# A change to a kernel

A Trainium2 kernel in raw Bass. Each change is traced through the code before it is run; then its result is given, and at the end why.

## The inputs

From the reference program:

~~~python
D_MODEL = 1024
BATCH = 1
SEQ = 256
DEPTH = 1
MEM_LEN = 256
ROPE_THETA = 500000.0
EPS = 1e-6
NEG = -1e30
Q_BLOCK = 128
N_BRANCH = 3
BRANCH_WIDTH = 512
A_HEADS = 8
A_HEAD_DIM = 64
A_ROT = A_HEAD_DIM // 4
IDX_HEADS = 8
IDX_DIM = 64
IDX_ROT = IDX_DIM // 4
TOPK_MAX = 256
B_HEADS = 8
B_NOPE = 64
B_ROPE = 32
B_VDIM = 64
B_QK = B_NOPE + B_ROPE
B_Q_RANK = 384
B_KV_RANK = 256
M_HEADS = 4
M_HEAD_DIM = 128
SPLITS = (
    A_HEADS * A_HEAD_DIM,
    A_HEADS * A_HEAD_DIM,
    A_HEADS * A_HEAD_DIM,
    IDX_HEADS * IDX_DIM,
    IDX_DIM,
    IDX_HEADS,
    BRANCH_WIDTH,
    B_Q_RANK,
    B_KV_RANK,
    B_ROPE,
    BRANCH_WIDTH,
    M_HEADS * M_HEAD_DIM,
    BRANCH_WIDTH,
    N_BRANCH * D_MODEL,
)
D_IN = (4 * A_HEADS * A_HEAD_DIM + IDX_DIM + IDX_HEADS + BRANCH_WIDTH
        + B_Q_RANK + B_KV_RANK + B_ROPE + BRANCH_WIDTH
        + M_HEADS * M_HEAD_DIM + BRANCH_WIDTH + N_BRANCH * D_MODEL)
CHUNK = 64
DA_HEADS = 4
DA_QK_DIM = D_MODEL // 16
def setup_inputs(seed=0):
    out = dict(first_inputs(seed))
    for name, value in second_inputs(seed + 1).items():
        if name != "x":
            out[name + "_2"] = value
    return out
def setup_inputs(seed=0):
    import zlib
    import numpy as np
    out = dict(_drawn_inputs(seed))
    spreads = {}
    factors = {'g_qn_a': 4.446,
     'g_kn_a': 7.616,
     'g_cq': 5.809,
     'g_ckv': 5.054,
     'g_qn_b': 5.232,
     'g_kn_b': 5.168,
     'g_mem': 8.0,
     'g_qn_m': 6.777,
     'g_kn_m': 7.871,
     'da_out_norm_2': 2.77,
     'norm_cross_2': 8.0,
     'norm_mem_2': 4.029,
     'cross_q_norm_2': 8.0,
     'cross_k_norm_2': 5.317,
     'b_group_2': 28.64,
     'b_expert_2': 29.377,
     'gla_out_norm_2': 4.15,
     'norm_ffn_2': 8.0}
    for name, (base, spread) in spreads.items():
        noise = np.random.default_rng([zlib.crc32(name.encode()), seed]).standard_normal(out[name].shape)
        drawn = base * np.exp(spread * noise) if base else spread * noise
        out[name] = __import__('jax').numpy.asarray(drawn.astype(out[name].dtype))
    for name, factor in factors.items():
        out[name] = (out[name] * factor).astype(out[name].dtype)
    return out
~~~

## The kernel

This version passes the check below. Parts that the changes do not touch are left out, as marked.

~~~python
import math
from contextlib import ExitStack
import numpy as np
import concourse.bass as bass
from concourse import mybir
F32 = mybir.dt.float32
I32 = mybir.dt.int32
BF16 = mybir.dt.bfloat16
U32 = mybir.dt.uint32
ALU = mybir.AluOpType
ACT = mybir.ActivationFunctionType
AX_X = mybir.AxisListType.X
P = 128
D = 1024
S = 256
TT = S // P
KD = D // P
# ... lines 18 to 39 left out
def two_block_layer(nc, A, out):
    ctx = ExitStack()
    with ctx:
        def sb(name, cols, dt=F32, parts=P):
            return ctx.enter_context(nc.sbuf_tensor(name, [parts, cols], dt))
# ... lines 45 to 47 left out
        PJ = sb("PJ", 2 * SLOT)
# ... lines 49 to 53 left out
        R3 = BIG2[:, 0:2048]
        IX = BIG2[:, 2048:2816]
        SEL = BIG2[:, 2816:3328]
        XT = BIG2[:, 3328:5376]
# ... lines 58 to 65 left out
        before = sb("before", P, BF16)
# ... lines 67 to 89 left out
        SMALL = sb("SMALL", 80)
# ... lines 91 to 96 left out
        X3, R1v, R3v = v2(X), v2(R1), v2(R3)
        ZTv = v2(ZT)
        XT3, R2T = kt(XT[:, :], KD), kt(R2[:, :], KD)
# ... lines 100 to 102 left out
        KNB = R3[:, 0:1024].rearrange("p (t h d) -> p t h d", t=TT, h=8)
        VB = R3[:, 1024:2048].rearrange("p (t h d) -> p t h d", t=TT, h=8)
# ... lines 105 to 112 left out
        DQ, DK, DV, GV, GG = (PJ[:, i * 1024:(i + 1) * 1024].rearrange("p (t n) -> p t n", t=TT) for i in range(5))
# ... lines 114 to 121 left out
        EL, EE, GQ, GK = (R3[:, i * 512:(i + 1) * 512] for i in range(4))
# ... lines 123 to 125 left out
        TH = [R3[:, h * 1024:(h + 1) * 1024] for h in range(2)]
# ... lines 127 to 143 left out
        R_gate, R_over = rt(424, TT, 32), rt(488, TT, 32)
        SELH = rt(552, TT, 16).bitcast(BF16)
        R_rs = SMALL[:, 76:78]
        X3T = kt(BIG2[:, 1280:3328], KD)
        M_xt = kt(R4[:, 512:1536], KD)
        M_o, M_gated, M_hid = GB[:, 0:1024], GB[:, 0:512], GB[:, 512:1024]
# ... lines 150 to 156 stand in the diff
        def quarters(T3):
            return [[T3[:, 4 * i:4 * i + 4, j * P:(j + 1) * P] for j in range(2)] for i in range(2)]
        spare = [R5[:, :], SQE[:, :], BIG2[:, 1280:5376], BIG1[:, 2048:6144]]
        OUT = v2(PJ)
        ACC = [ctx.enter_context(nc.psum_tensor(f"ACC{i}", [P, 1024], F32)) for i in range(2)]
        PAIR = [ctx.enter_context(nc.psum_tensor(f"PAIR{i}", [P, 1024], F32)) for i in range(2)]
# ... lines 163 to 206 left out
        x1_sums = sem("x1_sums")
# ... lines 208 to 266 left out
        chunks = [
            ("mk", 512, [(0, cols(A["w_mem_kv"][0], 0, 512))]),
            ("mv", 512, [(0, cols(A["w_mem_kv"][0], 512, 1024))]),
            ("cq", 384, [(0, cols(W1, IN_CQ, IN_CQ + 384))]),
            ("small", 360, [(0, cols(W1, IN_KI, IN_KI + 72)), (72, cols(W1, IN_CKV, IN_CKV + 288))]),
            ("qi", 512, [(0, cols(W1, 1536, 2048))]),
# ... lines 273 to 279 left out
            ("qm", 512, [(0, cols(W1, IN_QM, IN_QM + 512))]),
# ... lines 281 to 288 left out
        W2c = {"gr": (3072, 3088), "gqk": (1536, 2048), "dq": (0, 512), "dk": (512, 1024), "gv": (2048, 2560),
               "dv": (1024, 1536), "gg": (2560, 3072)}
# ... lines 291 to 297 left out
        w2_chunk("gr", "gqk", "dq", "dk", "gv")
        ckv_chunk(1)
        w2_chunk("gg", "dv")
# ... lines 301 to 311 left out
        landed_value, seen, user, slot_before = [], [0] * RING, [None] * (RING - 1) + [block_chunks[-1]], []
        for c, (name, _, parts) in enumerate(chunks):
            slot_before.append(user[slot_no[c]])
            user[slot_no[c]] = name
            seen[slot_no[c]] += 16 * len(parts)
            landed_value.append(seen[slot_no[c]])
        def slot_of(name):
            c = chunk_at[name]
            width = chunks[c][1]
            k = SLOT // width
            return slots[slot_no[c]][:, 0:k * width].rearrange("p (k n) -> p k n", k=k)
        acc_no, acc_uses, aux_no, aux_uses, last_job = {}, [0], {}, [0] * 4, {}
        def wait_full(eng, key):
            if key in acc_no:
                n = acc_no[key]
                eng.wait_ge(acc_full[n % 2], n // 2 + 1)
                return ACC[n % 2]
            b, n = aux_no[key]
            eng.wait_ge(aux_full[b], n + 1)
            return AUX[b]
        def wait_drained(eng, key):
            if key in acc_no:
                n = acc_no[key]
                eng.wait_ge(acc_free[n % 2], n // 2 + 1)
            else:
                b, n = aux_no[key]
                eng.wait_ge(aux_free[b], n + 1)
        def free_sem(key):
            return acc_free[acc_no[key] % 2] if key in acc_no else aux_free[aux_no[key][0]]
# ... lines 341 to 359 left out
        for t in range(TT):
            jobs["cq", t] = [PJ3[:, t, PJ_CQ + 128 * j:PJ_CQ + 128 * j + 128] for j in range(3)]
            jobs["ckv", t] = [PJ3[:, t, PJ_CKV + 128 * j:PJ_CKV + 128 * j + 128] for j in range(2)]
            jobs["qi", t] = [PJ3[:, t, PJ_QI + 128 * j:PJ_QI + 128 * j + 128] for j in range(4)]
# ... lines 364 to 369 left out
            jobs["qm", t] = [PJ3[:, t, PJ_QM + 128 * j:PJ_QM + 128 * j + 128] for j in range(4)]
            jobs["km", t] = [R1v[:, t, 128 * j:128 * j + 128] for j in range(4)]
            jobs["dq", t] = [DQ[:, t, 128 * j:128 * j + 128] for j in range(4)]
            jobs["dk", t] = [DK[:, t, 128 * j:128 * j + 128] for j in range(4)]
# ... lines 374 to 411 left out
        def _(pe):
# ... lines 413 to 429 left out
            def project(name, lhs, k=KD, a=0, width=512, key=None, between=None, after=None, ready=None):
                if name != "mk":
                    wait_chunk(name)
                bank, full = acc(key or name)
                w = slot_of(name)
                for t in range(TT):
                    if t and between:
                        between()
                    for i in range(k):
                        if name == "mk":
                            if i % 4 == 0:
                                wait_drained(pe, ("mem", t, i // 4))
                            if t == 0 and i in (0, 2):
                                pe.wait_ge(first_landed[i // 2], 16)
                            elif (t, i) == (0, 4):
                                wait_chunk(name)
                        if ready and t == 0:
                            ready(i)
                        mm = nc.tensor.matmul(bank[:, t * 512:t * 512 + width], lhs[:, i, t * P:(t + 1) * P],
                                              w[:, i, a:a + width], start=(i == 0), stop=(i == k - 1))
                        if (t, i) == (TT - 1, k - 1):
                            mm.then_inc(full, 1)
                        if after:
                            after(t * k + i + 1, TT * k)
                last_job[name] = key or name
            def project_t(name, rhs, tiles=4, m=P, after=None, k=KD, a=0, key=None):
                wait_chunk(name)
                bank, full = acc(key or name)
                w = slot_of(name)
                for j in range(tiles):
                    for i in range(k):
                        mm = nc.tensor.matmul(bank[0:m, j * S:(j + 1) * S], w[:, i, a + j * P:a + j * P + m],
                                              rhs[:, i, :], start=(i == 0), stop=(i == k - 1))
                        if (j, i) == (tiles - 1, k - 1):
                            mm.then_inc(full, 1)
                        if after:
                            after(j * k + i + 1, tiles * k)
                last_job[name] = key or name
            def project_rows(names, lhs, key, before=lambda t, h: None, by_half=False, order=range(KD), ready=lambda i: None):
                for t in range(TT):
                    for h in range(2):
# ... lines 471 to 476 left out
                        w = slot_of(names[h])
# ... lines 478 to 562 left out
            def project_blocks(name, src, T, sums, base=0, after=None, turned=False):
                c = block_chunks.index(name)
                wait_chunk(name)
                w = slot_of(name)
                w11, w12, w21, w22 = (w[:, 4 * j:4 * j + 4, 256 * i:256 * i + 256] for i in range(2) for j in range(2))
                x = quarters(src)
                products = [(w11, x[0][0], 0, 0), (w12, x[1][0], 0, 0), (S_a, T[:, 0], 1, 1), (S_b, T[:, 1], 2, 2),
                            (w21, T[:, 2], 3, 3), (w22, T[:, 3], 0, 4), (w12, x[1][1], 4, 0)]
                low, low_full = acc((name, "low"))
                n = 0
                for m, (left, right, w_sum, x_sum) in enumerate(products):
                    if m == 4:
                        high, high_full = acc((name, "high"))
                    bank = (low if m < 4 else high)[:, 256 * (m % 4):256 * (m % 4) + 256]
                    if w_sum:
                        pe.wait_ge(w_sums, 4 * c + w_sum)
                    if x_sum:
                        pe.wait_ge(sums, base + x_sum)
                    for j in range(2 if turned else 1):
                        for k in range(4):
                            if turned:
                                mm = nc.tensor.matmul(bank[:, j * P:(j + 1) * P], left[:, k, j * P:(j + 1) * P], right[:, k, :],
                                                      start=(k == 0), stop=(k == 3))
                            else:
                                mm = nc.tensor.matmul(bank, right[:, k, :], left[:, k, :], start=(k == 0), stop=(k == 3))
                            n += 1
                            last = k == 3 and (j == 1 or not turned)
                            if m == 6 and last:
                                mm.then_inc(high_full, 1)
                            elif m in (1, 3, 5) and last:
                                mm.then_inc(block_products, 1)
                            elif m == 4 and (j, k) == (0, 0):
                                mm.then_inc(low_full, 1)
                            if after:
                                after(n)
                acc_no[name] = acc_no[name, "high"]
                last_job[name] = name
            def spread(name, a, b, begin=0, ready=()):
                at = [a]
                def after(done, total):
                    if done == begin + 1:
                        for key in ready:
                            wait_drained(pe, key)
                    upto = a + (b - a) * max(done - begin, 0) // (total - begin)
# ... lines 607 to 609 left out
                return after
# ... lines 611 to 616 left out
            branches = {
                "A": (None, lambda j, h, d: PJ3[:, j, PJ_VA + P * h:PJ_VA + P * h + P], 1),
                "B": (plain_score(lambda t, h, i: QBT[0:96, 2 * h + i, t * P:(t + 1) * P],
                                  lambda h, i, nk: KBT[0:96, 2 * h + i, 0:nk]),
                      lambda j, h, d: R3[:, 1024 + 512 * j + P * h:1024 + 512 * j + P * h + P], 1),
                "M": (plain_score(lambda t, h, i: QMT[:, h, i * P:(i + 1) * P], lambda h, i, nk: KMT[:, h, :]),
                      lambda j, h, d: VM[:, j, P * h:P * h + P], 1),
                "DA": (None, lambda j, h, d: DV[:, j, P * h:P * h + P], 1),
# ... lines 625 to 633 left out
            def turn_rest(done, total):
                if done == 4:
# ... lines 636 to 640 left out
            project("mk", R2T, after=turn_rest)
            pe.wait_ge(gains_ready, 2)
            project_blocks("mv", R2T, T_x, mem_sums, after=lambda done: turn_rows("x0", 0) if done == 16 else None)
            wait_turned("x0")
            project("cq", XT3, width=384)
            project("small", XT3, width=360)
            def turn_latents(done):
                if done == 25:
# ... lines 649 to 652 left out
            project_blocks("qi", XT3, T_x, x0_sums, after=turn_latents)
# ... lines 654 to 656 left out
            project("uq", CQT, k=3, a=0, width=512, key="uq0")
            project("uq", CQT, k=3, a=512, width=256, key="uq1")
            project("ukv", CKVT, k=2, a=0, width=512, key="ukv0")
            project("ukv", CKVT, k=2, a=512, width=512, key="ukv1")
            pe.wait_ge(roped, 1)
            for t in range(TT):
                turn(t, ("qi", t))
                turn(2 + t, ("ki", t))
            project("qa", XT3)
            for t in range(TT):
                wait_drained(pe, ("qi", t))
# ... lines 668 to 676 left out
            project("ka", XT3, after=lambda done, total: dots(done - 1) if done <= 8 else None)
            project("va", XT3)
            project_t("za", XT3)
# ... lines 680 to 684 left out
            project_t("zb", XT3, after=spread("A", 0, 6, begin=7, ready=tiles + ["va"]))
            project_blocks("qm", XT3, T_x, x0_sums,
                           after=lambda done: attend("A", 5 + done // 5, 6 + done // 5) if done % 5 == 0 else None)
# ... lines 688 to 693 left out
            project_t("zm", XT3, after=spread("B", 0, 7, begin=5, ready=tiles))
            def end_b(done):
                if done in (8, 16, 24, 32):
                    attend("B", 6 + done // 8, 7 + done // 8)
                if done == 34:
                    pe.wait_ge(heads_normed, 5)
                    for t in range(TT):
                        turn(t, ("qm", t))
                        turn(2 + t, ("km", t))
                if done == 46:
                    for t in range(TT):
                        wait_drained(pe, ("qm", t))
                        wait_drained(pe, ("km", t))
                    pe.wait_ge(mv_scaled, 1)
                if done in (48, 54):
                    attend("M", (done - 48) // 6, (done - 48) // 6 + 1)
            def end_m(done):
                if done in (4, 13, 22, 31, 40):
                    attend("M", 2 + (done - 4) // 9, 3 + (done - 4) // 9)
            project_blocks("gate00", XT3, T_x, x0_sums, after=end_b, turned=True)
            project_blocks("gate01", XT3, T_x, x0_sums, after=end_m, turned=True)
            wait_drained(pe, ("O", first_unit["A"] + 7))
            for h in range(2):
                project_t("wb0", YT[:, 0:4, :], k=4, a=512 * h, key=f"wb0{h}")
            for n in (1, 2):
                project_blocks(f"gate{n}0", XT3, T_x, x0_sums, turned=True)
                project_blocks(f"gate{n}1", XT3, T_x, x0_sums, turned=True)
                wait_drained(pe, ("O", first_unit["ABM"[n]] + len(units["ABM"[n]]) - 1))
                for h in range(2):
                    project_t(f"wb{n}", YT[:, 4 * n:4 * n + 4, :], k=4, a=512 * h, key=f"wb{n}{h}")
# ... lines 724 to 727 left out
            R1T = kt(R1[:, :], KD)
            pe.wait_ge(merged_ready, 1)
            project_blocks("wout0", R1T, T_x, merged_sums, after=lambda done: pe.wait_ge(merged_ready, 2) if done == 4 else None)
            project_blocks("wout1", R1T, T_x, merged_sums)
            wait_turned("mem2")
# ... lines 733 to 739 stand in the diff
                mm = nc.tensor.matmul(bank[:, h * S:(h + 1) * S], GW[:, h * P:(h + 1) * P], GRT[:, :],
                                      start=True, stop=True)
            mm.then_inc(full, 1)
            project_blocks("dq", XT3, T_x, x1_sums)
            project_blocks("dk", XT3, T_x, x1_sums)
            project_blocks("gv", XT3, T_x, x1_sums)
            project_blocks("ckv1", R2T, T_mem2, mem2_sums)
            project_blocks("gg", XT3, T_x, x1_sums)
            pe.wait_ge(heads_normed, 6)
            turn(0, ("dq", 0))
            turn(2, ("dk", 0))
            turn(1, ("dq", 1))
# ... lines 752 to 771 left out
            turn(3, ("dk", 1))
            def make_states():
                wait_drained(pe, "kend")
                wait_drained(pe, "gv")
                for c in range(3):
                    bank, full = aux(c, ("state", c))
                    for h in range(2):
                        mm = nc.tensor.matmul(bank[:, h * 256:(h + 1) * 256], KEN[:, c % 2, 2 * (c // 2) + h, :],
                                              GV[:, c // 2, h * 256:(h + 1) * 256], start=True, stop=True)
                    mm.then_inc(full, 1)
            def finish_gla():
                wait_drained(pe, ("intra", 1))
                wait_drained(pe, ("state", 2))
                for t in range(TT):
                    bank, full = aux(2 + t, ("gla", t))
                    for h in range(4):
                        o = bank[:, h * P:(h + 1) * P]
                        nc.tensor.matmul(o, ATT[:, t, h, :], GV[:, t, h * P:(h + 1) * P], start=True, stop=False,
                                         skip_group_check=True)
                        for c in range(2):
                            if 2 * t + c:
                                mm = nc.tensor.matmul(bank[64 * c:64 * c + 64, h * P:(h + 1) * P],
                                                      QLZ[:, h, t * P + 64 * c:t * P + 64 * c + 64],
# ... lines 795 to 801 stand in the diff
            attend("DA", 0, 1)
            wait_drained(pe, "dv")
            project("ckv2", R2T, after=spread("DA", 1, 10))
            def turn_gla():
                attend("DA", 10)
                pe.wait_ge(mix_ready, 1)
                for t in range(TT):
                    turn(2 * t + 1, ("mix", t, 1))
            project("ckv3", R2T, after=lambda done, total: turn_gla() if done == 3 else None)
# ... lines 811 to 820 left out
            project_rows(("wo0", "wo1"), XT3, "wo", during_wo, order=(4, 5, 6, 7, 0, 1, 2, 3), ready=mix_ready_at)
# ... lines 822 to 837 left out
            project_rows(("wcq0", "wcq1"), XT3, "wcq", during_wcq, by_half=True)
# ... lines 839 to 846 left out
            def add_wco(t, h, ks):
                wait_chunk(f"wco{h}")
                for i in ks:
                    mm = nc.tensor.matmul(ACC[t][:, h * 512:(h + 1) * 512], XT3[:, i, t * P:(t + 1) * P],
                                          slot_of(f"wco{h}")[:, i, :], start=False, stop=False, skip_group_check=True)
# ... lines 852 to 939 left out
            def expert_rows(bank, g, kind, done):
# ... lines 941 to 949 left out
                mm.then_inc(done, 1)
# ... lines 951 to 1009 left out
            with pe.If(fullest > CAP):
# ... lines 1011 to 1019 left out
                with pe.Fori(0, N_EXPERTS) as e:
                    for s in range(3):
                        pe.wait_ge(all_landed[s], e * 16 + 16)
                    for t in range(TT):
                        for k in range(KD):
                            nc.tensor.matmul(AUX[0][:, :], XT3[:, k, t * P:(t + 1) * P], all_gates[0][:, k, :],
                                             start=(k == 0), stop=(k == KD - 1))
                        for k in range(KD):
                            mm = nc.tensor.matmul(AUX[1][:, :], XT3[:, k, t * P:(t + 1) * P], all_gates[1][:, k, :],
# ... lines 1029 to 1042 left out
        def _(sp):
            sp.dma_start(R1v[:, 0, :], A["mem"][0, 0:P, :]).then_inc(mem_landed[0], 16)
            for c, (name, width, parts) in enumerate(chunks):
                if slot_before[c]:
                    wait_full(sp, last_job[slot_before[c]])
                for first, src in parts:
                    k, n = src.shape[1], src.shape[2]
                    dst = slot_of(name)[:, 0:k, first:first + n]
# ... lines 1051 to 1061 left out
                if name == "wout0":
# ... lines 1063 to 1127 left out
        def _(pool):
# ... lines 1129 to 1170 left out
                return T3[:, t, a:a + n * w].rearrange("p (h d) -> p h d", h=n)
            def add(out, a, b, op, counter, value):
                g.tensor_tensor(out, a, b, op).then_inc(counter, 1)
                pool.wait_ge(counter, value)
            def add_steps(out, a, b, op, counter, value):
                for k in range(4):
# ... lines 1177 to 1183 stand in the diff
                w11, w12, w21, w22 = (w[:, 4 * j:4 * j + 4, 256 * i:256 * i + 256] for i in range(2) for j in range(2))
                if c:
                    pool.wait_ge(block_products, 3 * c - 1)
# ... lines 1187 to 1194 stand in the diff
                    wait_drained(pool, ("x0", t, h))
            wait_full(pool, "mv")
            x = quarters(XT3)
            add(T_x[:, 0], x[0][1], x[0][0], ALU.subtract, x0_sums, 1)
            add(T_x[:, 1], x[1][1], T_x[:, 0], ALU.subtract, x0_sums, 2)
            add(T_x[:, 2], x[1][1], x[0][1], ALU.subtract, x0_sums, 3)
            add(T_x[:, 3], T_x[:, 1], x[1][0], ALU.subtract, x0_sums, 4)
            weight_sums("qi")
            pool.wait_ge(trig_ready, 1)
            wait_drained(pool, "small")
            wait_drained(pool, "qi")
# ... lines 1206 to 1227 left out
            for name in ["qm"] + gate_chunks[0:3]:
                weight_sums(name)
            for k in range(2):
                wait_full(pool, ("O", first_unit["M"] + 2 + k))
            link(g.memset(causal[:, 128:256], 0.0))
# ... lines 1233 to 1242 stand in the diff
                weight_sums(name)
            weight_sums("gg")
            pool.wait_ge(decay_e, 1)
# ... lines 1246 to 1251 stand in the diff
            g.memset(R_first, -TAKEN)
            g.memset(R_two, -TAKEN)
            pool.wait_ge(router_landed, 32)
            g.tensor_tensor(kt(WR, KD), kt(WR, KD), GC[:, GC_FFN:GC_FFN + KD].unsqueeze(2).broadcast_to([P, KD, 36]),
                            ALU.mult).then_inc(router_scaled, 1)
        @block.scalar
        def _(act):
            a_ = nc.scalar
# ... lines 1260 to 1264 left out
            def square_rows(n, src, junk, ready, tiles=range(TT), col=64):
                for r in ready:
                    wait_drained(act, r) if r in acc_no else act.wait_ge(*r)
                for t in tiles:
                    last = a_.activation(junk[:, t, :], src[:, t, :], ACT.Square, scale=D ** -0.5,
# ... lines 1270 to 1272 left out
            def square_heads(src, dst, w):
# ... lines 1274 to 1276 left out
                a_.activation(dst, src, ACT.Square, scale=w ** -0.5).then_inc(squares_ready, 1)
            def drain(key, pairs):
                bank = wait_full(act, key)
                for dst, src in pairs:
                    last = a_.activation(dst, src(bank), ACT.Copy)
                last.then_inc(free_sem(key), 1)
            def by_token(T3, c, width=512):
                return [(T3[:, t, c:c + width], lambda b, t=t: b[:, t * 512:t * 512 + width]) for t in range(TT)]
            def drain_turned(key, dst, n, rows_=P):
                t = key[1]
                drain(key, [(dst[0:rows_, :, t * P:(t + 1) * P],
                             lambda b: b[0:rows_, 0:n * P].rearrange("p (k q) -> p k q", k=n))])
            def soften(name, a=0, b=None, drain_first=False):
                def take_turned(s):
# ... lines 1291 to 1296 left out
                    a_.activation(buf(PT, u)[:, 0:n], bank[:, 0:n], ACT.Copy).then_inc(free_sem(("T", u)), 1)
                U = len(units[name])
                for s in range(a, U + 2 if b is None else b):
                    if s >= 2 and drain_first:
                        take_turned(s)
                    if s < U:
# ... lines 1303 to 1306 left out
                        for i in range(2):
                            last = a_.activation(e[:, i, :], e[:, i, :], ACT.Exp, bias=stat(u, 0)[:, i:i + 1],
# ... lines 1309 to 1319 left out
            a_.activation(R3v[:, 0, :], R1v[:, 0, :], ACT.Square, scale=D ** -0.5, accum_out=SMALL[:, 64:65])
# ... lines 1321 to 1323 left out
            def drain_mem(key, c):
                bank = wait_full(act, key)
                for t in range(TT):
                    last = a_.activation(R1v[:, t, c:c + 512], bank[:, t * 512:(t + 1) * 512], ACT.Copy,
                                         scale=SMALL[:, 74 + t:75 + t])
                last.then_inc(free_sem(key), 1)
# ... lines 1330 to 1332 left out
            wait_drained(act, "mv")
            for t in range(TT):
                last = a_.activation(R1v[:, t, 512:1024], R1v[:, t, 512:1024], ACT.Copy, scale=SMALL[:, 74 + t:75 + t])
            last.then_inc(mv_scaled, 1)
            act.wait_ge(trig_arg, 2)
            a_.activation(trig[:, 128:192], trig[:, 64:128], ACT.Sin).then_inc(trig_ready, 1)
            drain("cq", by_token(PJ3, PJ_CQ, 384))
            drain("small", by_token(PJ3, PJ_KI, 360))
# ... lines 1341 to 1343 left out
            for t in range(TT):
                for j, (c, w) in enumerate(((PJ_CQ, 384), (PJ_CKV, 256))):
                    junk = ((SM[:, 0:384], SM[:, 384:640]), (SM[:, 640:1024], EX[:, 768:1024]))[t][j]
                    last = a_.activation(junk, PJ3[:, t, c:c + w], ACT.Square, scale=w ** -0.5,
                                         accum_out=SMALL[:, 68 + 2 * t + j:69 + 2 * t + j])
            last.then_inc(rows_squared, 1)
            drain("uq0", by_token(QB, 0))
            drain("uq1", by_token(QB, 512, 256))
            wait_drained(act, "uq1")
            square_heads(QB, SQ[:, 0:1536].rearrange("p (t n) -> p t n", t=TT), 96)
            for g in range(2):
                drain(f"ukv{g}", [(T[:, t, 4 * g:4 * g + 4, :],
                                   lambda b, t=t, a=a: b[:, t * 512:(t + 1) * 512].rearrange("p (h a d) -> p h a d", h=4, a=2)[:, :, a, :])
                                  for t in range(TT) for a, T in enumerate((KNB, VB))])
            for t in range(TT):
                drain_turned(("qi", t), QT4, 4)
                drain(("ki", t), [(KIT[:, t * P:(t + 1) * P], lambda b: b[:, 0:P])])
            act.wait_ge(kb_joined, 1)
            square_heads(R2[:, 0:1536], SQ[:, 0:1536], 96)
            drain("qa", by_token(PJ3, PJ_QA))
            for n in range(8):
# ... lines 1365 to 1367 left out
                for i in range(2):
                    bank = wait_full(act, ("dots", n, i))
                    a_.activation(buf(SM, n)[:, i * nk:(i + 1) * nk], bank[:, 0:nk], ACT.Relu).then_inc(
                        free_sem(("dots", n, i)), 1)
            drain("ka", by_token(PJ3, PJ_KA))
# ... lines 1373 to 1375 left out
            drain("va", by_token(PJ3, PJ_VA))
            def tanh_of(key, dst, cols_=lambda b: b[:, :], done=None):
                bank = wait_full(act, key)
                a_.activation(dst, cols_(bank), ACT.Tanh, scale=0.5).then_inc(done or tanh_ready, 1)
# ... lines 1380 to 1386 left out
            wait_drained(act, "qm")
# ... lines 1388 to 1395 left out
            for t in range(TT):
                drain_turned(("qm", t), QMT, 4)
                drain_turned(("km", t), KMT, 4)
            def tanh_gate(c):
                wait_drained(act, gate_chunks[c])
                a_.activation(TH[c % 2], TH[c % 2], ACT.Tanh, scale=0.5).then_inc(gate_tanh, 1)
# ... lines 1402 to 1412 left out
            def drain_mem2(key, T3, c):
                bank = wait_full(act, key)
                for t in range(TT):
                    last = a_.activation(T3[:, t, c:c + 512], bank[:, t * 512:(t + 1) * 512], ACT.Copy,
                                         scale=SMALL[:, 78 + t:79 + t])
                last.then_inc(free_sem(key), 1)
            def scale_mem2(key, T3, c):
                wait_drained(act, key)
                for t in range(TT):
                    part = T3[:, t, c:c + 512]
                    last = a_.activation(part, part, ACT.Copy, scale=SMALL[:, 78 + t:79 + t])
# ... lines 1424 to 1432 stand in the diff
                                     bias=GC[:, GC_GATEB + h:GC_GATEB + h + 1])
            last.then_inc(free_sem("gate_z"), 1)
            wait_drained(act, "gate_z")
            link(a_.activation(LA, LZ, ACT.Abs))
            link(a_.activation(LA, LA, ACT.Exp, scale=-1.0))
            a_.activation(LA, LA, ACT.Ln, bias=1.0).then_inc(decay_a, 1)
            act.wait_ge(decay_a, 2)
            a_.activation(EP, LC, ACT.Exp)
            a_.activation(EN, LC, ACT.Exp, scale=-1.0)
            a_.activation(EE, LE, ACT.Exp)
            a_.activation(EL, LSUM, ACT.Exp).then_inc(decay_e, 1)
            wait_drained(act, "dk")
            wait_drained(act, "dq")
            square_heads(PJ[:, 0:2048], SQ[:, :], 64)
            scale_mem2("ckv1", R1v, 512)
            act.wait_ge(gla_products, 1)
            act.wait_ge(gla_padded, 1)
            wait_drained(act, "gg")
            a_.activation(R3[:, 0:1024], GG.rearrange("p t n -> p (t n)"), ACT.Tanh, scale=0.5).then_inc(tanh_ready, 1)
            act.wait_ge(pads_cleared, 3)
            for t in range(TT):
                drain_turned(("dq", t), QT4, 4)
                drain_turned(("dk", t), KT4, 4)
            act.wait_ge(lambda_dots, 1)
            a_.activation(SMALL[:, 50:52], SMALL[:, 48:50], ACT.Exp).then_inc(lambda_exp, 1)
            act.wait_ge(heads_normed, 6)
            for t in range(TT):
                drain(("gla", t), [(OG[:, t, :], lambda b: b[:, :])])
# ... lines 1461 to 1467 stand in the diff
            drain_mem2("ckv2", R3v, 0)
            soften("DA", 9)
            for k in range(2):
                wait_drained(act, ("O", first_unit["C"] - 1 - k))
            square_heads(MIXA, SQ[:, 0:1024].rearrange("p (t n) -> p t n", t=TT), 128)
            for h in (1, 0):
                for t in range(TT):
                    drain_turned(("mix", t, h), XT3[:, 4 * h:4 * h + 4, :], 4)
# ... lines 1476 to 1480 left out
            for t in range(TT):
                for h in range(2):
# ... lines 1483 to 1485 left out
                    drain(key, [(CQN[:, t, h * 512:(h + 1) * 512], lambda b: b[:, 0:512])])
# ... lines 1487 to 1496 left out
            def square_x3(t, h):
                act.wait_ge(rows_out, 2 * t + h + 1)
                a_.activation(ZTv[:, t, h * 512:(h + 1) * 512], X3[:, t, h * 512:(h + 1) * 512], ACT.Square,
                              scale=D ** -0.5, accum_out=SMALL[:, 64 + 2 * t + h:65 + 2 * t + h]).then_inc(x3_squared, 1)
            def scale_rows(t):
                act.wait_ge(x3_scale, t + 1)
                a_.activation(ZTv[:, t, :].rearrange("q (k p) -> q k p", k=KD), X3[:, t, :].rearrange("q (p k) -> q k p", k=KD),
                              ACT.Copy, scale=R_rs[:, t:t + 1]).then_inc(rows_scaled, 1)
# ... lines 1505 to 1515 left out
            a_.activation(R_exp, R_dif, ACT.Exp).then_inc(route_exp, 1)
# ... lines 1517 to 1521 left out
            for g in range(GROUPS):
                act.wait_ge(moe_gate, g + 1)
                a_.activation(M_gated, AUX[2][:, :], ACT.Tanh, scale=0.5).then_inc(moe_tanh, 1)
# ... lines 1525 to 1528 left out
                a_.activation(M_place, AUX[3][:, 0:256], ACT.Copy).then_inc(moe_picks_t, 1)
# ... lines 1530 to 1532 left out
                for h in range(2 if g < GROUPS - 1 else 1):
                    act.wait_ge(moe_down[h], g + 1)
                    a_.activation(M_o[:, h * 512:(h + 1) * 512], AUX[2 + h][:, :], ACT.Copy).then_inc(moe_out[h], 1)
                load_after(g, 2)
            with act.If(fullest > CAP):
                with act.Fori(0, N_EXPERTS * TT) as u:
                    act.wait_ge(all_gate, u + 1)
                    a_.activation(M_gated, AUX[0][:, :], ACT.Tanh, scale=0.5).then_inc(all_tanh, 1)
                act.wait_ge(all_added, N_EXPERTS * TT)
            for h in range(2):
                act.wait_ge(y_done[h], 1)
                a_.activation(OUT[:, 0, h * 512:(h + 1) * 512], ACC[0][:, h * 512:(h + 1) * 512],
                              ACT.Copy).then_inc(out_ready[0], 1)
# ... lines 1546 to 1548 left out
        def _(dve):
# ... lines 1550 to 1587 left out
            def drain_rows(name, dst, gain, tiles=range(TT), table=GC):
                for t in tiles:
                    for h in range(2):
                        key = (name, t, h)
                        bank = wait_full(dve, key)
                        v.tensor_tensor(dst[:, 4 * h:4 * h + 4, t * P:(t + 1) * P],
                                        bank[:, :].rearrange("p (k q) -> p k q", k=4),
                                        table[:, gain + 4 * h:gain + 4 * h + 4].unsqueeze(2).broadcast_to([P, 4, P]),
                                        ALU.mult).then_inc(free_sem(key), 1)
# ... lines 1597 to 1616 left out
            def mask_scores(name, u, t, h):
# ... lines 1618 to 1634 left out
                ins.then_inc(free_sem(("S", u)), 1)
# ... lines 1636 to 1649 left out
            def take_output(name, u, t, h):
                bank = wait_full(dve, ("O", u))
                free = free_sem(("O", u))
# ... lines 1653 to 1661 left out
                else:
                    ins = v.tensor_copy(XT3[:, 2 * h:2 * h + 2, :], bank[:, :].rearrange("p (d q) -> p d q", d=2))
# ... lines 1664 to 1670 left out
            def combine(name, outs, parts=range(4)):
                c = block_chunks.index(name)
                low, high = (ACC[acc_no[name, half] % 2] for half in ("low", "high"))
                o11, o12, o21, o22 = outs
                def m(bank, i):
                    ap = bank[:, 256 * i:256 * i + 256]
                    return ap.rearrange("p (j q) -> p j q", j=2) if len(o11.shape) == 3 else ap
                m1, m2, m5, m6 = (m(low, i) for i in range(4))
                m7, m4, m3 = (m(high, i) for i in range(3))
                for part in parts:
                    if part < 3:
                        dve.wait_ge(block_products, 3 * c + part + 1)
                    if part == 0:
                        link(v.tensor_copy(o21, m1))
                        v.tensor_tensor(o11, m2, o21, ALU.add)
                    elif part == 1:
                        link(v.tensor_tensor(o21, m6, o21, ALU.add))
                        v.tensor_tensor(o12, m5, o21, ALU.add)
                    elif part == 2:
                        link(v.tensor_tensor(o22, m7, o21, ALU.add))
                        v.tensor_tensor(o21, o22, m4, ALU.subtract)
                        v.tensor_tensor(o22, m5, o22, ALU.add).then_inc(free_sem((name, "low")), 1)
                    else:
                        wait_full(dve, name)
                        v.tensor_tensor(o12, m3, o12, ALU.add).then_inc(free_sem(name), 1)
                        wait_drained(dve, name)
            def by_rows(T3, c=0):
                return [T3[:, t, c + 256 * i:c + 256 * i + 256] for i in range(2) for t in range(TT)]
            def gate_blocks(c, parts=range(4)):
                out = TH[c % 2].rearrange("p (i j t q) -> p i j t q", i=2, j=2, t=TT)
                combine(gate_chunks[c], [out[:, i, :, t, :] for i in range(2) for t in range(TT)], parts)
# ... lines 1702 to 1709 left out
            def silu_t(key, dst):
# ... lines 1711 to 1713 left out
                v.scalar_tensor_tensor(out=dst, in0=dst, scalar=1.0, in1=bank[:, :], op0=ALU.add,
                                       op1=ALU.mult).then_inc(free_sem(key), 1)
# ... lines 1716 to 1730 left out
            row_sums(T_x, quarters(R2T), mem_sums)
            norm_rows(1, X3, ZTv, 2, col=66)
            drain_rows("x0", XT3, GC_NORM)
            combine("mv", by_rows(R1v, 512))
# ... lines 1735 to 1767 left out
            combine("qi", by_rows(PJ3, PJ_QI), range(3))
            for t in range(TT):
                for name, n, dst, gain in (("cq", 3, CQT, GC_CQ), ("ckv", 2, CKVT, GC_CKV)):
                    bank = wait_full(dve, (name, t))
                    v.tensor_tensor(dst[:, :, t * P:(t + 1) * P], bank[:, 0:n * P].rearrange("p (k q) -> p k q", k=n),
                                    GC[:, gain:gain + n].unsqueeze(2).broadcast_to([P, n, P]),
                                    ALU.mult).then_inc(free_sem((name, t)), 1)
            combine("qi", by_rows(PJ3, PJ_QI), range(3, 4))
# ... lines 1776 to 1846 left out
            combine("qm", by_rows(PJ3, PJ_QM), range(0, 1))
            attention("A", 7, 9)
            combine("qm", by_rows(PJ3, PJ_QM), range(1, 2))
            attention("A", 9, 10)
            combine("qm", by_rows(PJ3, PJ_QM), range(2, 3))
            attention("A", 10)
            combine("qm", by_rows(PJ3, PJ_QM), range(3, 4))
# ... lines 1854 to 1871 left out
            for n in range(3):
# ... lines 1873 to 1875 left out
                for h in range(2):
# ... lines 1877 to 1883 left out
                    ins.then_inc(free_sem(key), 1)
# ... lines 1885 to 1892 left out
            row_sums(T_x, quarters(kt(R1[:, :], KD)), merged_sums)
            drain_rows("mem2", R2T, GC_MEM2)
            TMP = R4[:, 0:1024].rearrange("p (t n) -> p t n", t=TT)
            for h in range(2):
                combine(f"wout{h}", by_rows(TMP))
# ... lines 1898 to 1902 left out
                if h == 0:
                    row_sums(T_mem2, quarters(R2T), mem2_sums)
            for t in range(TT):
                norm_tile(t, X3, ZTv, 5 + t, col=76)
            combine("ckv0", by_rows(R1v, 0), range(2))
            drain_rows("x1", XT3, GC_MIX)
# ... lines 1909 to 1920 stand in the diff
                ins = v.tensor_tensor_scan(LSUM[:, one], ones[:, 0:64], LG_[:, one], 0.0, ALU.mult, ALU.add)
            link(ins)
            chunked_ = lambda ap: ap.rearrange("p (c i) -> p c i", i=CHUNK)
            ls = chunked_(LSUM)
            v.tensor_tensor(chunked_(LC), ls, ls[:, :, 31:32].broadcast_to([P, 8, CHUNK]), ALU.subtract)
            v.tensor_tensor(chunked_(LE), ls[:, :, 63:64].broadcast_to([P, 8, CHUNK]), ls, ALU.subtract).then_inc(decay_a, 1)
            combine("dk", by_rows(DK))
# ... lines 1928 to 1930 left out
            for dst, a, b in ((KNZ, GK, EN), (KPZ, GK, EP), (QLZ, GQ, EL)):
# ... lines 1932 to 1936 left out
            combine("gv", by_rows(GV))
            def apply_d():
                combine("ckv1", by_rows(R1v, 512))
# ... lines 1940 to 1948 left out
            combine("gg", by_rows(GG))
# ... lines 1950 to 1953 left out
            v.tensor_copy(KEN[64:128, 1, :, :], kb_[64:128]).then_inc(free_sem("kend"), 1)
            for t in range(TT):
# ... lines 1956 to 1959 left out
                v.copy_predicated(at, future[:, :].bitcast(U32).unsqueeze(1).unsqueeze(1).broadcast_to([P, 2, 2, P]),
                                  pb[:, 1]).then_inc(free_sem(("intra", t)), 1)
            for c in range(3):
                bank = wait_full(dve, ("state", c))
                for h in range(2):
                    for i in range(2):
                        r = slice(64 * i, 64 * i + 64)
                        u_ = bank[r, h * 256 + i * P:h * 256 + (i + 1) * P]
                        if c == 0:
                            ins = v.tensor_copy(ST[r, c, h, :], u_)
                        else:
                            ins = v.scalar_tensor_tensor(out=ST[r, c, h, :], in0=ST[r, c - 1, h, :],
                                                         scalar=DEC[r, 4 * h + c:4 * h + c + 1], in1=u_, op0=ALU.mult, op1=ALU.add)
                ins.then_inc(free_sem(("state", c)), 1)
                wait_drained(dve, ("state", c))
            dve.wait_ge(tanh_ready, 4)
            link(v.scalar_tensor_tensor(out=GG, in0=R3[:, 0:1024].rearrange("p (t n) -> p t n", t=TT), scalar=1.0, in1=GG,
                                        op0=ALU.add, op1=ALU.mult))
            dve.wait_ge(lambda_exp, 1)
            link(v.tensor_tensor(SMALL[:, 53:54], SMALL[:, 51:52], SMALL[:, 50:51], ALU.subtract))
            link(v.tensor_scalar(SMALL[:, 54:55], SMALL[:, 53:54], -LAM_INIT, None, ALU.add))
            def apply_out(view, gain, factor):
                def go():
                    for t in range(TT):
                        ins = scale_heads(hv(view[:, t, :], 4), 4 * t, 4)
                    link(ins)
# ... lines 1986 to 2005 left out
            def add_tile(key, t):
                bank = wait_full(dve, (key, t))
                v.tensor_tensor(X3[:, t, :], bank[:, :], X3[:, t, :], ALU.add).then_inc(free_sem((key, t)), 1)
                wait_drained(dve, (key, t))
            for t in range(TT):
                add_tile("wo", t)
                norm_tile(t, X3, ZTv, 7 + t)
                drain_rows("x2", XT3, GC_CROSS, [t])
# ... lines 2014 to 2029 left out
            def route(t):
                bank = wait_full(dve, ("router", t))
                v.scalar_tensor_tensor(out=R_log[:, t, 0:36], in0=bank[:, 0:36], scalar=R_rs[:, t:t + 1],
                                       in1=GB[:, GB_ROUTE:GB_ROUTE + 36], op0=ALU.mult,
                                       op1=ALU.add).then_inc(free_sem(("router", t)), 1)
# ... lines 2035 to 2044 left out
            def rank(t):
                dve.wait_ge(route_ready, t + 1)
                bank = wait_full(dve, ("ranks", t))
                v.scalar_tensor_tensor(out=R_rank[:, t, :], in0=bank[:, 0:32], scalar=1.0, in1=SELH[:, t, :], op0=ALU.add,
                                       op1=ALU.mult).then_inc(free_sem(("ranks", t)), 1)
# ... lines 2050 to 2090 left out
            v.tensor_tensor(R_over, R_over, R_gate, ALU.mult).then_inc(free_sem("totals"), 1)
# ... lines 2092 to 2119 left out
            with dve.If(fullest > CAP):
                dve.wait_ge(all_rows_turned, 1)
                for t in range(TT):
                    for h in range(2):
                        ins = v.tensor_tensor(XT3[:, 4 * h:4 * h + 4, t * P:(t + 1) * P],
# ... lines 2125 to 2164 left out
~~~

## The check

Each version is built for the chip and then run in the instruction-level simulator with its race detector on. The run must end, and the outputs must be finite and agree with the reference within bounds. A version can fail by a data race, a semaphore race, a deadlock, NaN or inf, wrong values, a read of memory that it has not written, or a refusal by the build. The simulator fills memory that was never written with NaN and refuses most reads of bytes that still belong to an earlier tile. The race detector takes semaphore waits and drains, with what follows from them, as order. Queue order serves between TensorE's matmuls and transposes, except in the row-tile case below; on another engine it does not order a compute instruction's write after an earlier compute instruction's read, whatever the distance. It also counts as data races, when nothing orders them, two engines on one PSUM bank and 32-partition quadrant, reads included; two matmuls from different row tiles of one tiling mode into one bank and quadrant; and two Pool instructions in which different Q7 cores both read or both write the same 16 partitions, the cores being counted from each operand's start partition. A wait on an engine's compute instruction covers its earlier compute instructions. Most reads of SBUF or PSUM bytes last written under another tensor's name are refused, padding included.

## Change 1, to the kernel above

~~~diff
--- before.py
+++ after.py
@@ -150,7 +150,7 @@
         M_hidt, M_place = kt(R3[:, 0:512], 4), R3[:, 512:768]
         M_pick, M_gpick = (R3[:, 768 + i * 256:1024 + i * 256].rearrange("p (t n) -> p t n", t=TT) for i in range(2))
         gate_chunks = [f"gate{n}{h}" for n in range(3) for h in range(2)]
-        block_chunks = ["mv", "qi", "qm"] + gate_chunks + ["wout0", "wout1", "ckv0", "dq", "dk", "gv", "ckv1", "gg"]
+        block_chunks = ["mv", "qi", "qm"] + gate_chunks + ["wout0", "wout1", "ckv0", "gqk", "dq", "dk", "gv", "ckv1", "gg", "dv"]
         WS = slots[RING - 1]
         S_a, S_b = (WS[:, 1024 * i:1024 + 1024 * i].rearrange("p (k n) -> p k n", k=4) for i in range(2))
         T_x, T_mem2 = (t.rearrange("p (i k q) -> p i k q", i=4, k=4) for t in (WS[:, 2048:4096], R5[:, 2048:4096]))
@@ -733,7 +733,7 @@
             project_blocks("ckv0", R2T, T_mem2, mem2_sums, after=lambda done: turn_rows("x1", 1) if done == 20 else None)
             wait_turned("x1")
             project_t("gr", XT3, tiles=1, m=16)
-            project_t("gqk", XT3)
+            project_blocks("gqk", XT3, T_x, x1_sums, turned=True)
             wait_drained(pe, "gr")
             bank, full = acc("gate_z")
             for h in range(2):
@@ -795,7 +795,8 @@
                                                       ST[:, 2 * t + c - 1, h // 2, :], start=False, stop=(c == 1),
                                                       skip_group_check=True)
                     mm.then_inc(full, 1)
-            project("dv", XT3, between=finish_gla, after=lambda done, total: make_states() if done == 4 else None)
+            project_blocks("dv", XT3, T_x, x1_sums,
+                           after=lambda done: make_states() if done == 8 else finish_gla() if done == 16 else None)
             for t in range(TT):
                 wait_drained(pe, ("dq", t))
                 wait_drained(pe, ("dk", t))
@@ -1177,7 +1178,7 @@
                     ins = g.tensor_tensor(out[:, k, :], a[:, k, :], b[:, k, :], op)
                 ins.then_inc(counter, 1)
                 pool.wait_ge(counter, value)
-            def weight_sums(name):
+            def first_sums(name):
                 c = block_chunks.index(name)
                 pool.wait_ge(slot_landed[slot_no[chunk_at[name]]], landed_value[chunk_at[name]])
                 w = slot_of(name)
@@ -1187,8 +1188,14 @@
                 add_steps(S_a, w21, w22, ALU.add, w_sums, 4 * c + 1)
                 add_steps(S_b, S_a, w11, ALU.subtract, w_sums, 4 * c + 2)
                 add_steps(w21, w11, w21, ALU.subtract, w_sums, 4 * c + 3)
+            def last_sum(name):
+                c = block_chunks.index(name)
+                w12 = slot_of(name)[:, 4:8, 0:256]
                 pool.wait_ge(block_products, 3 * c + 1)
                 add_steps(w12, w12, S_b, ALU.subtract, w_sums, 4 * c + 4)
+            def weight_sums(name):
+                first_sums(name)
+                last_sum(name)
             weight_sums("mv")
             for t in range(TT):
                 for h in range(2):
@@ -1233,10 +1240,12 @@
             g.memset(causal[0:64, 192:256], NEG).then_inc(pads_cleared, 1)
             for name in gate_chunks[3:6] + ["wout0", "wout1", "ckv0"]:
                 weight_sums(name)
+            first_sums("gqk")
             wait_full(pool, ("x1", 1, 1))
             wait_full(pool, ("x1", 1, 0))
             g.memset(ZT[:, :], 0.0).then_inc(pads_cleared, 1)
             g.memset(KEN, 0.0).then_inc(pads_cleared, 1)
+            last_sum("gqk")
             for name in ("dq", "dk"):
                 weight_sums(name)
             for name in ("gv", "ckv1"):
@@ -1246,6 +1255,7 @@
             g.tensor_tensor(KE, kt(GK, 2), kt(EE, 2), ALU.mult).then_inc(gla_ends, 1)
             g.tensor_tensor(QP, kt(GQ, 2), kt(EP, 2), ALU.mult)
             g.tensor_tensor(QN, kt(GQ, 2), kt(EN, 2), ALU.mult).then_inc(gla_products, 1)
+            weight_sums("dv")
             for t in range(TT):
                 wait_full(pool, ("mix", t, 0))
             g.memset(R_log[:, :, 36:40], NEG)
@@ -1424,9 +1434,8 @@
                 link(last)
             scale_mem2("ckv0", R1v, 0)
             drain("gr", [(GRT[:, :], lambda b: b[0:16, 0:S])])
-            bank = wait_full(act, "gqk")
-            a_.activation(GQ, bank[:, 0:512], ACT.Copy, scale=64 ** -0.5)
-            a_.activation(GK, bank[:, 512:1024], ACT.Copy).then_inc(free_sem("gqk"), 1)
+            wait_drained(act, "gqk")
+            a_.activation(GQ, GQ, ACT.Copy, scale=64 ** -0.5)
             bank = wait_full(act, "gate_z")
             for h in range(2):
                 last = a_.activation(LZ[:, h * S:(h + 1) * S], bank[:, h * S:(h + 1) * S], ACT.Identity,
@@ -1461,7 +1470,6 @@
             wait_drained(act, ("gla", 1))
             wait_drained(act, ("gla", 0))
             square_heads(OG, SQ[:, 0:1024].rearrange("p (t n) -> p t n", t=TT), 128)
-            drain("dv", by_token(DV, 0))
             soften("DA", 0, 9)
             act.wait_ge(gla_products, 1)
             act.wait_ge(gla_padded, 1)
@@ -1909,12 +1917,17 @@
             combine("ckv0", by_rows(R1v, 0), range(2, 4))
             rsqrt(2, SMALL[:, 64:66], SMALL[:, 78:80]).then_inc(mem2_scaled, 1)
             row_sums(T_x, quarters(XT3), x1_sums)
+            def combine_gqk(parts):
+                gqk = R3[:, 1024:2048].rearrange("p (i j t q) -> p i j t q", i=2, j=2, t=TT)
+                combine("gqk", [gqk[:, i, :, t, :] for i in range(2) for t in range(TT)], parts)
+            combine_gqk(range(2))
             lam = GB[:, GB_LAM:GB_LAM + 256].rearrange("p (a b d) -> p a b d", a=2, b=2)
             link(v.tensor_tensor(lam[:, :, 0, :], lam[:, :, 0, :], lam[:, :, 1, :], ALU.mult))
             v.tensor_reduce(SMALL[:, 48:50], lam[:, :, 0, :], AX_X, ALU.add).then_inc(lambda_dots, 1)
             dve.wait_ge(decay_a, 1)
             link(v.tensor_scalar(LZ, LZ, 0.0, 1 / 16, ALU.min, ALU.mult))
             link(v.scalar_tensor_tensor(out=LG_, in0=LA, scalar=-1 / 16, in1=LZ, op0=ALU.mult, op1=ALU.add))
+            combine_gqk(range(2, 4))
             combine("dq", by_rows(DQ))
             for c in range(8):
                 one = slice(64 * c, 64 * c + 64)
~~~

### Trace

1. The hunks, in order.
   - `block_chunks` gains "gqk" after "ckv0" and "dv" at the end.
   - PE: "gqk" becomes `project_blocks(..., turned=True)`, with a low and a high ACC bank.
   - PE: "dv" becomes `project_blocks`, with `make_states` at done 8 and `finish_gla` at done 16.
   - Pool: `weight_sums` splits into `first_sums` and `last_sum`.
   - Pool: `first_sums("gqk")` comes before the ZT and KEN memsets, `last_sum("gqk")` after them, and `weight_sums("dv")` after `gla_products`.
   - ACT: the copies from PSUM into GQ and GK become `wait_drained(act, "gqk")` and an in-place scale of GQ.
   - ACT: `drain("dv", by_token(DV, 0))` is removed.
   - DVE: `combine_gqk` writes R3[:, 1024:2048], parts 0 and 1 before the lambda products, parts 2 and 3 after LG_.

2. Numbering. With 0-based indices, mv 0, qi 1, qm 2, gates 3 to 8, wout0 9, wout1 10, ckv0 11, gqk 12, dq 13, dk 14, gv 15, ckv1 16, gg 17, dv 18. PE issues block products in that order. For gqk, the three increments on m = 1, 3, 5 take `block_products` from 36 to 39. DVE parts 0, 1, 2 wait for 37, 38, 39. Pool's sums raise `w_sums` to 49, 50, 51, 52, and PE waits `4 * c + w_sum` with c = 12. The counters agree.

3. Does the split of the sums block Pool or PE? `first_sums` gives 49 to 51. `last_sum` waits `block_products >= 37`, which needs only products 0 and 1. Product 1 is w12 against x[1][0], and the in-place change of w12 follows that wait. PE reaches product 2 with sum 1 and product 3 with sum 2, both given by `first_sums`. Product 6 needs sum 4. The intervening Pool waits are for ("x1", 1, 1) and ("x1", 1, 0), turned before gqk. No cycle arises there.

4. Layout of the combined output. `turned` writes bank columns as j by 128 output features and then the 256 tokens split by block. In `combine_gqk`, R3[:, 1024:2048] is viewed as (i j t q), sizes 2, 2, 2, 128. `gqk[:, i, :, t, :]` is [P, 2, 128], so `m` reshapes 256 columns to (2, 128). i = 0 fills 1024:1536, which is GQ = R3[:, 2 * 512:3 * 512]; i = 1 fills 1536:2048, GK. Element (i, j, t, q) falls at 1024 + 512i + 256j + 128t + q, matching the old bank copy with tiles of S = 256. Shapes close.

5. Now the wait order on ACT. After the change the stream reads `drain("gr", ...)`, `wait_drained(act, "gqk")`, scale of GQ, `bank = wait_full(act, "gate_z")`, the Identity into LZ, Abs, Exp, and then `a_.activation(LA, LA, ACT.Ln, bias=1.0).then_inc(decay_a, 1)`. What satisfies `wait_drained(act, "gqk")`? `project_blocks` ends with `acc_no[name] = acc_no[name, "high"]`. For the high number n the wait is `acc_free[n % 2] >= n // 2 + 1`. The increment for it is in combine part 3: `v.tensor_tensor(o12, m3, o12, ALU.add).then_inc(free_sem(name), 1)`.

6. Where does DVE issue part 3 of gqk? The stream is `combine_gqk(range(2))`, covering parts 0 and 1 only; two lambda operations; `dve.wait_ge(decay_a, 1)`; LZ; LG_; then `combine_gqk(range(2, 4))`. Part 3 stands behind `decay_a >= 1`.
   - `decay_a` starts at 0. Its first printed increment is ACT's Ln, and the other is DVE's own LE subtraction, further down still.
   - ACT cannot reach Ln until gqk is drained.
   - DVE cannot drain gqk until Ln completes.

   This is a closed cycle of two engines.

7. Could another user lift the high bank's free count to n // 2 + 1? Each count is the drain of one job on that bank. A later job there would itself have to be filled and drained. The next DVE drains, combine("dq") onward, stand behind the same wait on DVE, and ACT is stopped as well. Earlier drains give at most n // 2. The cycle holds.

8. A second path to the same cycle, by bank count. Say gr takes ACC number a. Then gqk low is a + 1, gqk high a + 2, and gate_z a + 3, on the low bank. Low is freed by part 2: `v.tensor_tensor(o22, m5, o22, ALU.add).then_inc(free_sem((name, "low")), 1)`. That too is in `range(2, 4)`. The body of `acc` is left out, so its free wait is not asserted here; the ACT wait in step 5 is printed and suffices. The old version had ACT itself drain the gqk bank before gate_z, so DVE's `decay_a` wait depended on nothing DVE owed.

9. Is gqk able to finish filling? PE needs a high bank two after gr, and ACT frees gr in its `drain`, which precedes the blocked wait. So the stop is at the drain, not the fill. Parts 0 and 1 wait for 37 and 38, which PE can reach, so DVE does arrive at `decay_a`.

10. The removed "dv" drain. Base lines had ACT copy the bank into DV and increment the free semaphore. PE still has `wait_drained(pe, "dv")` after `attend("DA", 0, 1)`. Block products need `combine("dv", ...)`. The diff adds no such call on DVE, and the old dv was one plain product with no low and high halves to combine. Nothing changed in this diff writes DV or frees ("dv", "high"). That would be a further hang, but the run stops before it.

11. Other places.
    - `user[...] = block_chunks[-1]` now names "dv", which has a `last_job` entry from `project_blocks`, so the lookup works.
    - S_a and S_b for dv are rewritten only after `block_products >= 3 * 18 - 1 = 53`; gg's increments end at 54, and the 53rd is after its S_b product (m = 3), so that reuse closes.
    - The in-place ACT scale of GQ sits after a drain wait covering DVE's write.
    - Earlier readers of R3[:, 1024:2048] are partly in left-out lines.

12. Weighing. The cycle ACT (gqk drained) to DVE (`decay_a`) to ACT is fixed by program order and holds on every schedule. It comes before the missing dv drain. A race on R3 from unseen earlier readers is only possible. The forecast is that the run stops with ACT and DVE waiting on each other.

Verdict before the run: it deadlocks (chance of passing: 2 in 100).

### Result

The version deadlocked.

~~~text
DeadlockException: Deadlock detected!
simulate(): machine quiescent with 31 timeline(s) still parked — deadlock:
  core 0 I-1656: parked on SemWait { wait: SyncWait { sync_type: semaphore, id: 121, ant_name: Some("acc_free0"), wait_mode: sem_ge_imm, wait_value: Some(23), wait_reg: None }, receive_overhead_ns: 29 }
  core 0 I-3850: parked on SemWait { wait: SyncWait { sync_type: semaphore, id: 119, ant_name: Some("acc_full0"), wait_mode: sem_ge_imm, wait_value: Some(25), wait_reg: None }, receive_overhead_ns: 0 }
  core 0 I-4488: parked on SemWait { wait: SyncWait { sync_type: semaphore, id: 157, ant_name: Some("block_products"), wait_mode: sem_ge_imm, wait_value: Some(40), wait_reg: None }, receive_overhead_ns: 35 }
  core 0 I-4932: parked on SemWait { wait: SyncWait { sync_type: semaphore, id: 122, ant_name: Some("acc_free1"), wait_mode: sem_ge_imm, wait_value: Some(23), wait_reg: None }, receive_overhead_ns: 8 }
[cut]
~~~

## Trying a fix

Steps 6 and 8 found it: `acc_free1` >= 23 is ACT's gqk drain, `acc_free0` >= 23 PE's gate_z bank. DVE's `decay_a` wait lies in the cut or beyond. Parts 2 and 3 must precede it; delaying ACT leaves PE blocked. Step 10's missing dv combine is added.

~~~diff
--- before.py
+++ after.py
@@ -1925,8 +1925,8 @@
             link(v.tensor_tensor(lam[:, :, 0, :], lam[:, :, 0, :], lam[:, :, 1, :], ALU.mult))
             v.tensor_reduce(SMALL[:, 48:50], lam[:, :, 0, :], AX_X, ALU.add).then_inc(lambda_dots, 1)
+            combine_gqk(range(2, 4))
             dve.wait_ge(decay_a, 1)
             link(v.tensor_scalar(LZ, LZ, 0.0, 1 / 16, ALU.min, ALU.mult))
             link(v.scalar_tensor_tensor(out=LG_, in0=LA, scalar=-1 / 16, in1=LZ, op0=ALU.mult, op1=ALU.add))
-            combine_gqk(range(2, 4))
             combine("dq", by_rows(DQ))
             for c in range(8):
@@ -1992,4 +1992,5 @@
             link(v.tensor_tensor(SMALL[:, 53:54], SMALL[:, 51:52], SMALL[:, 50:51], ALU.subtract))
             link(v.tensor_scalar(SMALL[:, 54:55], SMALL[:, 53:54], -LAM_INIT, None, ALU.add))
+            combine("dv", by_rows(DV))
             def apply_out(view, gain, factor):
                 def go():
~~~

Parts 2 and 3 need only PE's gqk products and Pool's sums, so both ACC banks come free before `decay_a` is awaited. The dv combine follows the state drains that `finish_gla` awaits and precedes attention on DVE, so it closes no new cycle. The two added bank jobs leave ACC parity unchanged. The left-out slot assignment for dv, beside T_x in the last slot, and unseen readers of R3 remain the risks. Chance of passing: 77 in 100.

The patched version passed the check.

The pass, in the simulator and not on a chip, confirms that the deadlock is gone: the patch cures it. All block combines of the change stay. It gives up DVE's `LZ` and `LG_` work between parts 1 and 2 of gqk. The dv combine was not tested alone. The cause gave both parked waits to engines as fact, but the messages name no engine. `acc_free1` >= 23 agrees with ACT's printed wait for gqk; that `acc_free0` >= 23 is PE's gate_z bank is only likely, as the body of `acc` is left out. That the dv combine precedes attention on DVE rests on left-out lines. The two added bank jobs come with the change, and they leave the ACC parity as it was only for the jobs after dv; from gate_z to dv's low half it is shifted by one.

## Why change 1 failed

An engine runs its stream in order, so a wait must not stand ahead of the increment on which it depends through another engine. The rule comes from the code's in-order streams and semaphore counts. Before the change ACT itself drained the gqk bank ahead of gate_z, so `decay_a` depended on no later DVE work. A chip would hang too: the Trainium skill, "Debugging Trainium Hangs", names unsatisfiable semaphore waits as a cause.

The trace in hindsight. Steps 5 and 6 decided it, and both hold.

Step 4 describes the turned bank wrongly: in the 256 columns of a product, j numbers two groups of 128 output features, which lie on the partitions, and each group has 128 columns, the tokens of one block. Its offsets in R3 hold.

Step 8 left the bank cycle unasserted because the body of `acc` is left out; the parked `acc_free0` wait likely is that cycle, so PE was held as well. Step 10's missing dv drain is a real omission in the printed lines. The patched version supplies it, and a hang from it alone was not run. Step 11 left earlier readers of R3[:, 1024:2048] to omitted lines; the patched version ran with no race reported there, with parts 2 and 3 issued earlier.

To carry over. When a PSUM drain moves from one engine to another, list every wait that the new engine makes ahead of the drain's last part, those between its parts included. Check that no such wait needs an increment that comes only after a wait for the drain's own free semaphore, and that each removed drain has a successor.
